# A change to a kernel

A Trainium2 kernel in raw Bass. Each change is traced through the code before it is run; then its result is given, and at the end why.

## The inputs

From the reference program:

~~~python
D_MODEL = 1024
BATCH = 1
SEQ = 256
DEPTH = 1
DEC_BATCH = 1
DEC_SEQ = 1024
PAST_LEN = 512
GRID_W = 64
HEAD_DIM = 64
N_Q_HEADS = 8
N_KV_HEADS = 2
Q_GROUP = N_Q_HEADS // N_KV_HEADS
ATTN_Q_W = N_Q_HEADS * HEAD_DIM
ATTN_KV_W = N_KV_HEADS * HEAD_DIM
Q_BLOCK = 128
ROPE_THETA = 10000.0
DN_HEADS = 8
DN_DK = 64
DN_DV = 64
DN_QK_W = DN_HEADS * DN_DK
DN_V_W = DN_HEADS * DN_DV
DN_CONV = 5
DN_CHUNK = 64
D_FF = -(-8 * D_MODEL // (3 * 256)) * 256
EPS = 1e-6
IN_WIDTHS = (ATTN_Q_W, ATTN_KV_W, ATTN_KV_W, DN_QK_W, DN_QK_W, DN_V_W, DN_V_W,
             2 * DN_HEADS, 2 * DN_HEADS, D_MODEL, D_MODEL)
IN_W = sum(IN_WIDTHS)
kernel_name = 'hybrid_gqa_gdn_prefix_diffusion_step'
_drawn_inputs = setup_inputs
def setup_inputs(seed: int = 0) -> dict:
    key = jax.random.key(seed)
    ks = jax.random.split(key, 32)
    nrm = lambda k, shape, s: jax.random.normal(k, shape, jnp.float32) * s
    dt = jax.random.uniform(ks[13], (DEPTH, 2, DN_HEADS), jnp.float32, 0.001, 0.1)
    return {
        'x_prompt': nrm(ks[0], (BATCH, SEQ, D_MODEL), 1.0),
        'x_sample': nrm(ks[1], (DEC_BATCH, DEC_SEQ, D_MODEL), 1.0),
        'cache_k': nrm(ks[2], (DEC_BATCH, DEPTH, PAST_LEN, N_KV_HEADS, HEAD_DIM), 1.0),
        'cache_v': nrm(ks[3], (DEC_BATCH, DEPTH, PAST_LEN, N_KV_HEADS, HEAD_DIM), 1.0),
        'state_fwd': nrm(ks[4], (DEC_BATCH, DEPTH, DN_HEADS, DN_DK, DN_DV), 0.1),
        'state_bwd': nrm(ks[5], (DEC_BATCH, DEPTH, DN_HEADS, DN_DK, DN_DV), 0.1),
        'c': nrm(ks[6], (DEC_BATCH, D_MODEL), 1.0),
        'c_ctx': nrm(ks[7], (D_MODEL,), 1.0),
        'w_ada': nrm(ks[8], (DEPTH, D_MODEL, 6 * D_MODEL), 0.5 * D_MODEL ** -0.5),
        'b_ada': nrm(ks[9], (DEPTH, 6 * D_MODEL), 0.02),
        'norm1_g': 1.0 + nrm(ks[10], (DEPTH, D_MODEL), 0.1),
        'w_in': nrm(ks[11], (DEPTH, D_MODEL, IN_W), D_MODEL ** -0.5),
        'q_norm_g': 1.0 + nrm(ks[12], (DEPTH, HEAD_DIM), 0.1),
        'k_norm_g': 1.0 + nrm(ks[14], (DEPTH, HEAD_DIM), 0.1),
        'conv_w': nrm(ks[15], (DEPTH, DN_CONV, 2 * DN_QK_W + DN_V_W), DN_CONV ** -0.5),
        'a_log': jnp.log(jax.random.uniform(ks[16], (DEPTH, 2, DN_HEADS), jnp.float32, 1.0, 16.0)),
        'dt_bias': jnp.log(jnp.expm1(dt)),
        'dn_norm_g': 1.0 + nrm(ks[17], (DEPTH, DN_DV), 0.1),
        'w_pa': nrm(ks[18], (DEPTH, ATTN_Q_W, D_MODEL), ATTN_Q_W ** -0.5),
        'w_pb': nrm(ks[19], (DEPTH, DN_V_W, D_MODEL), DN_V_W ** -0.5),
        'w_o': nrm(ks[20], (DEPTH, D_MODEL, D_MODEL), D_MODEL ** -0.5),
        'norm2_g': 1.0 + nrm(ks[21], (DEPTH, D_MODEL), 0.1),
        'w_gate': nrm(ks[22], (DEPTH, D_MODEL, D_FF), D_MODEL ** -0.5),
        'w_up': nrm(ks[23], (DEPTH, D_MODEL, D_FF), D_MODEL ** -0.5),
        'w_down': nrm(ks[24], (DEPTH, D_FF, D_MODEL), D_FF ** -0.5),
    }
def setup_inputs(seed=0):
    import zlib
    import numpy as np
    out = dict(_drawn_inputs(seed))
    spreads = {}
    factors = {'cache_k': 8.0,
     'cache_v': 8.0,
     'state_fwd': 8.0,
     'state_bwd': 28.817,
     'q_norm_g': 8.0,
     'dn_norm_g': 5.401}
    for name, (base, spread) in spreads.items():
        noise = np.random.default_rng([zlib.crc32(name.encode()), seed]).standard_normal(out[name].shape)
        drawn = base * np.exp(spread * noise) if base else spread * noise
        out[name] = jnp.asarray(drawn.astype(out[name].dtype))
    for name, factor in factors.items():
        out[name] = (out[name] * factor).astype(out[name].dtype)
    return out
~~~

## The kernel

This version passes the check below. Parts that the changes do not touch are left out, as marked.

~~~python
from contextlib import ExitStack
import numpy as np
import concourse.bass as bass
from concourse import mybir
F32 = mybir.dt.float32
F32R = mybir.dt.float32r
I32 = mybir.dt.int32
ACT = mybir.ActivationFunctionType
ALU = mybir.AluOpType
AX_X = mybir.AxisListType.X
P = 128
D = 1024
KT = D // P
CTX, LAT = 256, 1024
T = CTX + LAT
NT = T // P
GN = 320
NG = T // GN
FF = 2816
FT = FF // P
# ... lines 21 to 30 left out
PADDED = T + 8
HT = T // 2
# ... lines 33 to 41 left out
def ada_and_norm(nc, io, keep, h_hi, h_lo):
    with ExitStack() as ctx:
        sb = lambda n, s, d=F32: ctx.enter_context(nc.sbuf_tensor(n, s, d))
        sem = lambda n: ctx.enter_context(nc.semaphore(n))
# ... lines 46 to 61 left out
        x_in = [sem(f"x_in{i}") for i in range(NT)]
# ... lines 63 to 96 left out
                sp.dma_start(keep["w_raw"][:, p], io["w_in"][p]).then_inc(keep["w_in_sems"][p], 16)
# ... lines 98 to 234 left out
def split_product(nc, out, w_hi, w_lo, a_hi, a_lo, ks, first=True, last=True):
    for n, k in enumerate(ks):
        for q, (w, a) in enumerate(((w_hi, a_hi), (w_hi, a_lo), (w_lo, a_hi))):
            ins = nc.tensor.matmul(out, w(k), a(k), start=(first and n == 0 and q == 0), stop=(last and n == len(ks) - 1 and q == 2))
    return ins
def in_projection(nc, io, keep, tab, h_hi, h_lo):
    with ExitStack() as ctx:
        sb = lambda n, s, d=F32: ctx.enter_context(nc.sbuf_tensor(n, s, d))
        sem = lambda n: ctx.enter_context(nc.semaphore(n))
        ROWS, DR0 = NT * NH, CONV_TILES + 1
        raw, whi, wlo = keep["w_raw"], keep["w_hi"], keep["w_lo"]
# ... lines 246 to 263 left out
        ps = [ctx.enter_context(nc.psum_tensor(f"proj_ps{i}", [P, 512], F32)) for i in range(8)]
# ... lines 265 to 271 left out
        w_in = keep["w_in_sems"]
        stored = [sem("stored0"), sem("stored1")]
# ... lines 274 to 280 left out
        rows_done, squared, summed, rooted, inverse, rows_scaled, v_rows, cols_done, cols_out = (
# ... lines 282 to 348 left out
        def evacuate(copy, g, t, p, conv, done):
            pieces = segments(g * GN, (g + 1) * GN) if conv else [(g * GN, (g + 1) * GN, 0)]
            src = ps[4 * p + g] if conv else ps[g]
# ... lines 352 to 367 left out
        def _(act):
            cp = lambda o, s: nc.scalar.activation(o, s, ACT.Copy)
            def split_hi(t, p, arrivals, wait=True):
                act.wait_ge(w_in[p], 16 * arrivals)
                if wait:
                    act.wait_ge(group_done, 4 * t - 4)
                cp(whi[:, p], raw[:, p]).then_inc(hi_ready, 1)
# ... lines 375 to 457 left out
        def _(dve):
# ... lines 459 to 494 left out
            def split_lo(t, p, wait=True):
                dve.wait_ge(hi_ready, t + 1)
                if wait:
                    dve.wait_ge(group_done, 4 * t - 4)
                nc.vector.tensor_tensor(wlo[:, p], raw[:, p], whi[:, p].bitcast(F32), ALU.subtract).then_inc(lo_ready, 1)
            def conv(i, first):
                for p in range(2):
# ... lines 502 to 515 left out
                    for c in range(CONV):
                        src = padded[:, p, c:c + PADDED - 4]
# ... lines 518 to 532 left out
            def scaled(j):
# ... lines 534 to 567 left out
        def _(pe):
# ... lines 569 to 624 left out
            def cols(j, n):
# ... lines 626 to 629 left out
                for m in range(4):
                    src = qn(j)[:, m * P:(m + 1) * P] if n == 0 else tile[:, j % 2, m * P:(m + 1) * P]
# ... lines 632 to 658 left out
def delta_scan(nc, io, keep, tab, h_hi, h_lo):
    with ExitStack() as ctx:
        sb = lambda n, s, d=F32: ctx.enter_context(nc.sbuf_tensor(n, s, d))
        sem = lambda n: ctx.enter_context(nc.semaphore("d_" + n))
        H4, NU = 4, 2 * NT
# ... lines 664 to 669 left out
        XB = sb("x_base", [P, 2, NH, P], F32R)
# ... lines 671 to 674 left out
        XX = sb("x_inv", [P, 2, 2, H4, P], F32R)
# ... lines 676 to 684 left out
        A = [ctx.enter_context(nc.psum_tensor(f"bank_A{e}", [P, 512], F32)) for e in range(2)]
# ... lines 686 to 701 left out
        LV = list(range(4, LEVELS))
# ... lines 703 to 709 left out
        half = lambda h: slice(64 * (h % 2), 64 * (h % 2) + 64)
# ... lines 711 to 755 left out
        def _(sp):
            def load_kq(u):
                src = io["delta_t"][tile(u)][:, 1024:2048].rearrange("p (t n) -> p t n", t=2)
                sp.dma_start(kq[:, u % 4], src).then_inc(kq_in[u % 4], 16)
            def load_kv(u):
                src = io["delta_t"][tile(u)][:, 0:1024].rearrange("p (t n) -> p t n", t=2)
                sp.dma_start(kv[:, u % 2], src).then_inc(kv_in[u % 2], 16)
            def load_rows(u):
                for c in range(2):
                    if has(u - 2):
                        sp.wait_ge(e["a_out"], a_index["k", u - 2, c, 1] + 1)
                    src = io["g_rows"][u % 2, tile(u), 4 * c:4 * c + 4].rearrange("h n -> (h n)").partition_broadcast(P)
# ... lines 768 to 916 left out
        def _(act):
            def split_hi(t):
                act.wait_ge(fw_in[t % 2], 16 * (FILL0 // 2 + t // 2 + 1))
                if t >= 2:
                    act.wait_ge(e["fill_ps"], 2 * t - 2)
                nc.scalar.activation(fhi[:, t % 2], fraw[:, t % 2], ACT.Copy).then_inc(e["fill_hi"], 1)
# ... lines 923 to 963 left out
        def _(dve):
            def split_lo(t):
                dve.wait_ge(e["fill_hi"], t)
                nc.vector.tensor_tensor(flo[:, t % 2], fraw[:, t % 2], fhi[:, t % 2].bitcast(F32), ALU.subtract).then_inc(e["fill_lo"], 1)
# ... lines 968 to 997 left out
            def products(k, c):
                dve.wait_ge(e["nb_ready"], 2 * k + c + 1)
                n, d = NTf[:, k % 4, c], DT[:, k % 2, c]
                for odd in range(2):
                    a = a_index["k", k, c, odd]
                    ps = A[a % 2][:].rearrange("p (h t i) -> p h t i", h=2, t=2)
# ... lines 1004 to 1072 left out
        def _(pe):
# ... lines 1074 to 1079 left out
            def fill(u, s):
                for t, g, lo, hi in pieces[u, s]:
# ... lines 1082 to 1088 left out
                    for i in range(lo, hi):
                        k, part = divmod(i, 3)
# ... lines 1091 to 1095 left out
            def recur(u, c):
                if c in (0, 2):
                    operand, done = ((kT, "ks_ps"), None, (qT, "qs_ps"))[c]
# ... lines 1099 to 1135 left out
            def body(u):
                for i, lv in enumerate(LV):
                    src = (lambda x, c, m: XB[:, x, 4 * c + m]) if lv == LV[0] else (lambda x, c, m: XX[:, c, x, m])
# ... lines 1139 to 1197 left out
def gate_and_keys(nc, io, keep, K2, Vs, Qh, Ql):
    with ExitStack() as ctx:
        sb = lambda n, s, d=F32: ctx.enter_context(nc.sbuf_tensor(n, s, d))
        sem = lambda n: ctx.enter_context(nc.semaphore(n))
# ... lines 1202 to 1217 left out
        of = sb("o_fwd", [P, NT, 512])
# ... lines 1219 to 1224 left out
        z_in, z_act, added, squared, summed, small, scaled, o_turned, gated = (
            sem(n) for n in ("z_in", "z_act", "o_added", "o_squared", "o_summed", "o_small", "o_scaled", "o_turned", "o_gated_s"))
        o_in = [sem(f"o_in{j}") for j in range(5)]
        od_out = keep["od_out"]
# ... lines 1229 to 1329 left out
        def _(act):
            cp = lambda o, s: nc.scalar.activation(o, s, ACT.Copy)
# ... lines 1332 to 1374 left out
        def _(dve):
# ... lines 1376 to 1379 left out
            def gate(j):
                dve.wait_ge(o_turned, j + 1)
                if j >= OUT:
                    dve.wait_ge(od_out[j % OUT], 16 * (j // OUT))
# ... lines 1384 to 1417 left out
            step(nc.vector.tensor_tensor(Vs[:, :, :, HD:P], by_head(v[:]), Vs[:, :, :, 0:HD].bitcast(F32), ALU.subtract))
            for j in range(5, NT):
                o_sum(j)
            dve.wait_ge(summed, NT)
# ... lines 1422 to 1425 left out
            for g in range(2):
                for j0 in range(0, KTILES, 4):
                    w = min(4, KTILES - j0) * P
                    dve.wait_ge(k_hi, n + 1)
                    low = K2[64:128, g, j0 * P:j0 * P + w]
                    nc.vector.tensor_tensor(low, t_ps[n % 2][64:128, 0:w], low.bitcast(F32), ALU.subtract).then_inc(k_lo, 1)
                    n += 1
            for c in range(2):
                dve.wait_ge(q_hi, c + 1)
                nc.vector.tensor_tensor(flat(Ql[:, 0, 4 * c:4 * c + 4]), q_ps(1 + c), flat(Qh[:, 0, 4 * c:4 * c + 4]).bitcast(F32), ALU.subtract).then_inc(q_lo, 1)
# ... lines 1436 to 1442 stand in the diff
        LEAD, EARLY, LAG = 7, 4, 2
        SBANKS, SLOTS, HL, UR = 4, 12, 3, 8
        TILES = [(2 + i, CTX, 3, True) for i in range(LAT // P)] + [(i, 0, 1, False) for i in range(CTX // P)]
# ... lines 1446 to 1451 left out
        first_of = [base[4 * t] for t in range(len(TILES))]
# ... lines 1453 to 1477 left out
        names = ("gain_in q_in q_rows q_raw q_squared q_mean q_root q_step dup_done q_hi q_lo scores_done block_maxed neg_max "
                 "exp_done t_done hi_ready lo_ready pv_done inv_ready diag_ready wide_ps wide_ready low_ready high_ready sum_ready out_ready").split()
        e = {n: sem(n) for n in names}
        stored = [sem(f"stored{n}") for n in range(2)]
# ... lines 1482 to 1486 left out
        PREP = {t: first_of[t - 1] - LEAD for t in range(1, len(TILES))}
        PREP[len(TILES) - 1] = PREP[len(TILES) - 2] + 10
        prep_at = lambda p, offset: [t for t in range(1, len(TILES)) if PREP[t] + offset == p]
# ... lines 1490 to 1495 stand in the diff
        def block_of(x):
            u = unit_of[x]
            k = x - base[u]
# ... lines 1499 to 1506 left out
        def exps_slice(u, a, j):
# ... lines 1508 to 1510 left out
            return pf[:, base[u] % SLOTS, a * CTX + j * P:a * CTX + j * P + P]
        @block.sync
        def _(sp):
# ... lines 1514 to 1523 left out
            def store(t):
                row = TILES[t][0]
                sp.wait_ge(e["out_ready"], 4 * t + 4)
                sp.dma_start(io["oa_t"][:, :, row * P:(row + 1) * P].rearrange("m p n -> p m n"), oT[:, t % 2]).then_inc(stored[t % 2], 16)
            for t in range(1, len(TILES)):
# ... lines 1529 to 1540 stand in the diff
            def m_bank(freed, count):
                if m_last:
                    pe.wait_ge(*m_last.pop())
                m_last.append((freed, count))
# ... lines 1545 to 1615 left out
        def _(act):
            cp = lambda o, s: nc.scalar.activation(o, s, ACT.Copy)
            nc.scalar.preload_act_table_set("natural_log_exp_and_others")
            def raw(t):
# ... lines 1620 to 1622 left out
                cp(flat(q0[:]), m_ps[:]).then_inc(e["q_raw"], 1)
# ... lines 1624 to 1628 left out
            def queries_hi(t, c):
                act.wait_ge(e["dup_done"], 2 * t + c - 1)
                cp(flat(Qh[:, t % 3, 4 * c:4 * c + 4]), m_ps[:]).then_inc(e["q_hi"], 1)
# ... lines 1632 to 1643 left out
            def exps_hi(p):
# ... lines 1645 to 1647 left out
                cp(ph[:, p % HL], t_ps[p % 2][:]).then_inc(e["hi_ready"], 1)
            def output_low(u):
# ... lines 1650 to 1652 left out
                cp(flat(low[:, u % 2]), o_ps[64:128, 0:256]).then_inc(e["low_ready"], 1)
            def body(p):
# ... lines 1655 to 1660 left out
                for t in prep_at(p, 1):
                    raw(t)
                for t in prep_at(p, 4):
                    root(t)
                for t in prep_at(p, 14):
# ... lines 1666 to 1671 stand in the diff
            over_heads = lambda a: a.unsqueeze(1).to_broadcast([P, NH, HD])
            twice = lambda a: a.unsqueeze(2).to_broadcast([P, NH, 2, HD])
            both = qd[:].rearrange("p h (r d) -> p h r d", r=2)
            pool.wait_ge(e["gain_in"], 16)
            before = []
            def squares(t):
                pool.wait_ge(e["q_raw"], t)
                nc.gpsimd.tensor_tensor(qt[:], q0[:], q0[:], ALU.mult).then_inc(e["q_squared"], 1)
                before[:] = [(e["q_squared"], t)]
            def queries(t):
                rotary, n = TILES[t][3], steps_to(t)
                pick = lambda a, at: a.rearrange("p h (x i) -> p h x i", x=2)[:, :, :, at:at + 16]
                sin = lambda part: rt[:, 1].rearrange("p (x i) -> p x i", x=2)[:, :, 16 * part:16 * part + 16].unsqueeze(1).to_broadcast([P, NH, 2, 16])
                before[:] = [(e["q_step"], steps_to(t + 1))]
# ... lines 1686 to 1697 left out
                for part in range(2):
                    nc.gpsimd.tensor_tensor(pick(qt[:], 16 * part), pick(q1[:], 16 - 16 * part), sin(part), ALU.mult).then_inc(e["q_step"], 1)
# ... lines 1700 to 1707 left out
            def output(u):
# ... lines 1709 to 1713 left out
                pool.wait_ge(*before.pop())
# ... lines 1715 to 1719 left out
                if t >= 2:
                    pool.wait_ge(stored[t % 2], 16 * (t // 2))
                nc.gpsimd.tensor_tensor(oT[:, t % 2, 2 * g + pr], u_[:, u % 2], invb[:, u % 2], ALU.mult).then_inc(e["out_ready"], 1)
                before[:] = [(e["out_ready"], u + 1)]
            def body(p):
                for u in units_at(p, inv_at):
                    diagonal(u)
                for u in units_at(p, done_at):
                    output(u)
                for t in prep_at(p, 2):
# ... lines 1730 to 1735 stand in the diff
            def mean(t):
                dve.wait_ge(e["q_squared"], t)
                nc.vector.tensor_reduce(st[:, 0], qt[:], AX_X, ALU.add).then_inc(e["q_mean"], 1)
                dve.wait_ge(e["q_mean"], 2 * t - 1)
                nc.vector.tensor_scalar(st[:, 1], st[:, 0], HD * EPS, None, ALU.add).then_inc(e["q_mean"], 1)
            def queries_lo(t, c):
                dve.wait_ge(e["q_hi"], 2 * t + c - 1)
                nc.vector.tensor_tensor(flat(Ql[:, t % 3, 4 * c:4 * c + 4]), m_ps[:], flat(Qh[:, t % 3, 4 * c:4 * c + 4]).bitcast(F32), ALU.subtract).then_inc(e["q_lo"], 1)
# ... lines 1744 to 1755 left out
            def exps_lo(p):
# ... lines 1757 to 1759 left out
                nc.vector.tensor_tensor(pl[:, p % HL], t_ps[p % 2][:], ph[:, p % HL].bitcast(F32), ALU.subtract).then_inc(e["lo_ready"], 1)
# ... lines 1761 to 1780 left out
            def body(p):
# ... lines 1782 to 1792 left out
                    mean(t)
                for t in prep_at(p, 14):
                    queries_lo(t, 0)
# ... lines 1796 to 1809 stand in the diff
def mix_out(nc, io, keep, w, x1, h_hi, h_lo):
    with ExitStack() as ctx:
        tag = "m_"
        sb = lambda n, s, d=F32: ctx.enter_context(nc.sbuf_tensor(tag + n, s, d))
# ... lines 1814 to 1833 stand in the diff
        x1s = (x1a, x1)
        mod, mod_s = keep["mod"], keep["mod_scale"]
        cp = lambda o, s: nc.scalar.activation(o, s, ACT.Copy)
        groups = lambda p, a: ps[p][:, a:a + 2, 0:GN]
        two = lambda a: a.rearrange("p (g n) -> p g n", g=2)
        tok = lambda s: slice(s * HT, (s + 1) * HT)
# ... lines 1840 to 1865 stand in the diff
                s, t = u // N, u % N
                sp.wait_ge(e["lo"], u - 1)
                sp.dma_start(raw[:, u % 2], io["w_mix"][t]).then_inc(w_in[u % 2], 16)
                if t < KT and t >= 2:
# ... lines 1870 to 1880 stand in the diff
                    sp.wait_ge(e["x1_ready"], t + 1)
                    sp.dma_start(io["x1_t"][t], x1a[:, t]).then_inc(e["x_out"], 16)
            for p in range(2):
                sp.wait_ge(e["lo"], NU - 1 + p)
                sp.dma_start(raw[:, p], io["w_up"][p]).then_inc(w["up_in"][p], 16)
            sp.wait_ge(e["x_out"], 16 * KT)
        @block.gpsimd
        def _(pool):
            for n in range(2 * KT):
                pool.wait_ge(e["weighted"], 2 * n + 2)
                nc.gpsimd.tensor_tensor(gate[:, n % 2, 0], gate[:, n % 2, 0], gate[:, n % 2, 1], ALU.add).then_inc(e["summed"], 1)
                pool.wait_ge(e["m_hi"], n + 1)
                nc.gpsimd.tensor_tensor(m_lo[:, n % KT], gate[:, n % 2, 0], m_hi[:, n % KT].bitcast(F32), ALU.subtract).then_inc(e["m_lo"], 1)
        @block.scalar
        def _(act):
            def split_hi(u):
                act.wait_ge(w_in[u % 2], 16 * (u // 2 + 1))
                if u >= 2:
# ... lines 1899 to 1907 stand in the diff
                if m >= 2:
                    act.wait_ge(e["sq_summed"], m - 1)
                nc.scalar.activation(sq[:, m % 2], x1a[:, m], ACT.Square).then_inc(e["x1_sq"], 1)
            def root():
                act.wait_ge(e["norm"], 1)
                nc.scalar.activation(rstd[:, 1], rstd[:, 0], ACT.Sqrt).then_inc(e["norm"], 1)
            def shifted(m):
                act.wait_ge(e["scaled"], m + 1)
# ... lines 1916 to 1929 stand in the diff
                if t < KT:
                    n = s * KT + t
                    act.wait_ge(g_in[n % 2], 32 * (n // 2 + 1))
                    nc.scalar.activation(gate[:, n % 2], gate[:, n % 2], ACT.Sigmoid).then_inc(e["sig"], 1)
                    act.wait_ge(e["summed"], n + 1)
                    cp(m_hi[:, t], gate[:, n % 2, 0]).then_inc(e["m_hi"], 1)
                elif s == 0:
                    split_o(t)
# ... lines 1938 to 1946 left out
        def _(dve):
            def split_lo(u):
                dve.wait_ge(e["hi"], u + 1)
                if u >= 2:
# ... lines 1951 to 1959 stand in the diff
                nc.vector.tensor_scalar(two(rstd[:, 0]), groups(1, 2), 1.0 / D, EPS, ALU.mult, ALU.add).then_inc(e["norm"], 1)
            def inverse():
                dve.wait_ge(e["norm"], 2)
                nc.vector.reciprocal(rstd[:, 0], rstd[:, 1]).then_inc(e["norm"], 1)
                dve.wait_ge(e["norm"], 3)
            def scaled(m):
                if m >= 2:
                    dve.wait_ge(e["h_lo"], m - 1)
                for lo, hi, seg in half_segments(0, 0, HT):
                    last = nc.vector.scalar_tensor_tensor(xs[:, m % 2, lo:hi], x1a[:, m, lo:hi], mod_s[:, 1, m, seg:seg + 1], rstd[:, 0, lo:hi], ALU.mult, ALU.mult)
                last.then_inc(e["scaled"], 1)
            def low(m):
                dve.wait_ge(e["h_hi"], m + 1)
# ... lines 1973 to 1986 stand in the diff
                if s == 0 and t >= KT:
                    split_o(t)
                if NORM0 + 4 <= u < NORM0 + 4 + KT:
                    scaled(u - NORM0 - 4)
                dve.wait_ge(e["done"], u + 1)
                if t < KT:
                    n = s * KT + t
                    dve.wait_ge(e["sig"], n + 1)
                    for b in range(2):
# ... lines 1996 to 2003 stand in the diff
                    last.then_inc(e["x1_ready"], 1)
                if u == NORM0:
                    mean()
# ... lines 2007 to 2011 left out
        def _(pe):
            part = lambda a, g: lambda k: a[:, k, g * GN:(g + 1) * GN]
            of = lambda a, p: lambda k: a[:, p, k]
            def sum_of_squares(m):
                pe.wait_ge(e["x1_sq"], m + 1)
                for g in range(2):
                    last = nc.tensor.matmul(ps[1][:, 2 + g, 0:GN], keep["ones"][:], sq[:, m % 2, g * GN:(g + 1) * GN], start=(m == 0), stop=(m == KT - 1))
                last.then_inc(e["sq_summed"], 1)
            for u in range(NU):
                s, t, p = u // N, u % N, u % 2
                pe.wait_ge(e["lo"], u + 1)
                if u >= 2:
                    v = u - 2
                    if v % N < KT:
                        pe.wait_ge(e["weighted"], 2 * gated(v) + 2)
# ... lines 2027 to 2044 stand in the diff
                if u == NORM0:
                    sum_of_squares(KT - 2)
                    sum_of_squares(KT - 1)
def feed_forward(nc, io, keep, w, x1, h_hi, h_lo):
    with ExitStack() as ctx:
        sb = lambda n, s, d=F32: ctx.enter_context(nc.sbuf_tensor("f_" + n, s, d))
        sem = lambda n: ctx.enter_context(nc.semaphore("f_" + n))
        raw, whi, wlo = w["raw"], w["hi"], w["lo"]
        f_hi = sb("ff_hi", [P, FT, HT], F32R)
        f_lo = sb("ff_lo", [P, FT, HT], F32R)
        sg = sb("silu_gate", [P, 2, HT])
        hf = sb("ff_f32", [P, 2, HT])
        xs, rstd = sg[:, 0], sg[:, 1]
        ps = [ctx.enter_context(nc.psum_tensor(f"f_ps{p}", [P, 4, 512], F32)) for p in range(2)]
        names = "hi lo done sig prod f_hi f_lo y_t".split()
        E = [{n: w["up_" + n] if half == 0 and n in ("hi", "lo") else sem(f"{n}{half}") for n in names} for half in range(2)]
        W_IN = [w["up_in"], [sem(f"w_in{p}") for p in range(2)]]
        STORED = [[sem(f"stored{half}{p}") for p in range(2)] for half in range(2)]
        x1_in = [sem(f"x1_in{p}") for p in range(2)]
        x1_sq, sq_summed, norm, scaled, h_hi_new, h_lo_new = (sem(n) for n in "x1_sq sq_summed norm scaled h_hi h_lo".split())
        block = ctx.enter_context(nc.Block())
        mod, mod_s = keep["mod"], keep["mod_scale"]
        NU = 2 * FT
        PARTS = ((0, 8), (8, 15), (15, 22))
        NS = NU + 3 * KT
        cp = lambda o, s: nc.scalar.activation(o, s, ACT.Copy)
# ... lines 2071 to 2084 left out
        def _(sp):
            def load_part(half, m, c):
# ... lines 2087 to 2089 left out
                sp.dma_start(raw[:, s % 2, 0:b - a], io["w_down"][m][:, a:b]).then_inc(W_IN[half][s % 2], 16)
            def up(half, i, first, last):
                if first and half:
                    for t in range(2):
                        sp.wait_ge(E[0]["lo"], NS - 1 + t)
                        sp.dma_start(raw[:, t], io["w_up"][t]).then_inc(W_IN[1][t], 16)
# ... lines 2096 to 2141 left out
        def _(act):
            def split_hi(half, t, slot, arrivals, nk=KT, wait=True):
                act.wait_ge(W_IN[half][slot], 16 * arrivals)
                if wait:
                    act.wait_ge(E[half]["done"], t - 1)
                elif half:
                    act.wait_ge(E[0]["done"], NS - 1 + t)
                cp(whi[:, slot, 0:nk], raw[:, slot, 0:nk]).then_inc(E[half]["hi"], 1)
# ... lines 2150 to 2192 left out
        def _(dve):
            def split_lo(half, t, slot, nk=KT, wait=True):
                dve.wait_ge(E[half]["hi"], t + 1)
                if wait:
                    dve.wait_ge(E[half]["done"], t - 1)
                elif half:
                    dve.wait_ge(E[0]["done"], NS - 1 + t)
                nc.vector.tensor_tensor(wlo[:, slot, 0:nk], raw[:, slot, 0:nk], whi[:, slot, 0:nk].bitcast(F32), ALU.subtract).then_inc(E[half]["lo"], 1)
# ... lines 2201 to 2233 left out
            def down(half, m):
# ... lines 2235 to 2242 left out
                dve.wait_ge(E[half]["done"], NU + 3 * m + 3)
# ... lines 2244 to 2249 left out
                for g in range(2):
                    for lo, hi, seg in half_segments(half, g * GN, (g + 1) * GN):
                        src = hf[:, q, lo:hi] if half == 0 else x1[:, m, lo:hi]
# ... lines 2253 to 2259 left out
        def _(pe):
            part = lambda a, g: lambda k: a[:, k, g * GN:(g + 1) * GN]
            of = lambda a, p, k0=0: lambda k: a[:, p, k - k0]
            def up(half, i, first, last):
                e = E[half]
                for q in range(2):
                    f = 2 * i + q
                    for u in range(2):
                        pe.wait_ge(e["lo"], 2 * f + u + 1)
                        if not first:
                            pe.wait_ge(e["sig"] if u == 0 else e["prod"], f - 1)
# ... lines 2271 to 2276 left out
                        ins.then_inc(e["done"], 1)
            def sum_of_squares(n):
                pe.wait_ge(x1_sq, n + 1)
                for g in range(2):
                    ins = nc.tensor.matmul(ps[0][:, 2 + g, 0:GN], keep["ones"][:], sg[:, n % 2, g * GN:(g + 1) * GN], start=(n == 0), stop=(n == KT - 1))
                ins.then_inc(sq_summed, 1)
            def down(half, m):
# ... lines 2284 to 2286 left out
                for c, (a, b) in enumerate(PARTS):
                    s = NU + 3 * m + c
# ... lines 2289 to 2294 left out
                    for g in range(2):
                        ins = split_product(nc, ps[q][:, g, 0:GN], of(whi, s % 2, a), of(wlo, s % 2, a), part(f_hi, g), part(f_lo, g), range(a, b), first=(c == 0), last=(c == 2))
                    ins.then_inc(e["done"], 1)
                    if half == 0:
# ... lines 2299 to 2313 stand in the diff
        sb = lambda n, s, d=F32: ctx.enter_context(nc.sbuf_tensor(n, s, d))
        keep = {
            "ident": sb("ident_sb", [P, P]),
            "mod": sb("mod", [P, 48, 2]),
            "mod_scale": sb("mod_scale", [P, 2, KT, 2]),
            "bg": sb("beta_gate_cols", [P, NT, 32]),
            "ones": sb("ones_sb", [P, P]),
# ... lines 2321 to 2326 stand in the diff
            tab = c0.enter_context(nc.sbuf_tensor("scalar_table", [P, 2, NT, SCW], F32))
            h_hi = [c0.enter_context(nc.sbuf_tensor("h_hi0", [P, KT, HT], F32R))]
            h_lo = [c0.enter_context(nc.sbuf_tensor("h_lo0", [P, KT, HT], F32R))]
            keep["w_raw"] = c0.enter_context(nc.sbuf_tensor("w_raw", [P, 2, KT, P], F32))
            keep["w_hi"] = c0.enter_context(nc.sbuf_tensor("w_hi", [P, 2, KT, P], F32R))
            keep["w_lo"] = c0.enter_context(nc.sbuf_tensor("w_lo", [P, 2, KT, P], F32R))
            with ExitStack() as c1:
                h_hi.append(c1.enter_context(nc.sbuf_tensor("h_hi1", [P, KT, HT], F32R)))
                h_lo.append(c1.enter_context(nc.sbuf_tensor("h_lo1", [P, KT, HT], F32R)))
                keep["c_act"] = c1.enter_context(nc.sbuf_tensor("c_silu", [P, KT, 2], F32))
                keep["b_ada"] = c1.enter_context(nc.sbuf_tensor("b_ada_sb", [P, 48], F32))
                keep["gains"] = c1.enter_context(nc.sbuf_tensor("norm_gains", [P, 2, KT], F32))
                ada_and_norm(nc, io, keep, h_hi, h_lo)
                in_projection(nc, io, keep, tab, h_hi, h_lo)
            with ExitStack() as c2:
                sb2 = lambda n, s, d=F32: c2.enter_context(nc.sbuf_tensor(n, s, d))
# ... lines 2343 to 2350 stand in the diff
def constants():
    i = np.arange(P)
    tri = (i[:, None] <= i[None, :]).astype(np.float32)
# ... lines 2354 to 2387 left out
        "w_in": tiles_of(w[:, cols]),
# ... lines 2389 to 2396 left out
        "w_mix": np.concatenate([tiles_of(np.concatenate([a["w_pa"][0], a["w_pb"][0]], 0)), tiles_of(a["w_o"][0])], 0),
# ... lines 2398 to 2409 left out
    io = {n: nc.dram_tensor(f"{n}_dram", a.shape, mybir.dt.from_np(a.dtype), kind="ExternalInput").ap() for n, a in data.items()}
    for n, shape in SCRATCH.items():
        io[n] = nc.dram_tensor(n, shape, F32, kind="Internal").ap()
    for n, shape in RESULTS.items():
        io[n] = nc.dram_tensor(f"{n}_out", shape, F32, kind="ExternalOutput").ap()
# ... lines 2415 to 2420 left out
~~~

## The check

Each version is built for the chip and then run in the instruction-level simulator with its race detector on. The run must end, and the outputs must be finite and agree with the reference within bounds. A version can fail by a data race, a semaphore race, a deadlock, NaN or inf, wrong values, a read of memory that it has not written, or a refusal by the build. The simulator fills memory that was never written with NaN and refuses most reads of bytes that still belong to an earlier tile. The race detector takes semaphore waits and drains, with what follows from them, as order. Queue order serves between TensorE's matmuls and transposes, except in the row-tile case below; on another engine it does not order a compute instruction's write after an earlier compute instruction's read, whatever the distance. It also counts as data races, when nothing orders them, two engines on one PSUM bank and 32-partition quadrant, reads included; two matmuls from different row tiles of one tiling mode into one bank and quadrant; and two Pool instructions in which different Q7 cores both read or both write the same 16 partitions, the cores being counted from each operand's start partition. A wait on an engine's compute instruction covers its earlier compute instructions. Most reads of SBUF or PSUM bytes last written under another tensor's name are refused, padding included.

## Change 1, to the kernel above

~~~diff
--- before.py
+++ after.py
@@ -1436,7 +1436,7 @@
             dve.wait_ge(z_act, 4)
             for j in range(NT):
                 gate(j)
-def attend(nc, io, keep, K2, Vs, Qh, Ql):
+def attend(nc, io, keep, w, K2, Vs, Qh, Ql):
     with ExitStack() as ctx:
         sb = lambda n, s, d=F32: ctx.enter_context(nc.sbuf_tensor("t_" + n, s, d))
         sem = lambda n: ctx.enter_context(nc.semaphore("t_" + n))
@@ -1490,6 +1490,11 @@
         inv_at = lambda u: base[u] + 2 if per_unit(UNITS[u][0]) > 1 else base[u] - 1
         units_at = lambda p, at: [u for u in range(len(UNITS)) if at(u) == p]
         done_at = lambda u: base[u + 1] - 1 + LAG
+        MERGE_TILE = 5
+        EARLY_K = (4, 5, 6, 7, 0, 1, 2, 3)
+        early = lambda a, n: a[:, EARLY_K[n], (0 if n < 4 else CTX):HT]
+        o_split_at = lambda p: [n for n in range(KT) if first_of[MERGE_TILE] + 12 + 8 * n == p]
+        w_split_at = lambda p: [k for k in range(2) if first_of[MERGE_TILE] + 82 + 8 * k == p]
         def positions(body):
             for p in range(-LEAD, NP_ + LAG + 3):
                 body(p)
@@ -1529,12 +1534,23 @@
                 load(t)
                 if t >= 2:
                     store(t - 2)
+                if t == MERGE_TILE:
+                    for n in keep["od_out"]:
+                        sp.wait_ge(n, 16 * (NT // 5))
+                    for n in range(2):
+                        sp.wait_ge(stored[n], 16 * len([v for v in range(3) if v % 2 == n]))
+                    for k in range(4):
+                        sp.dma_start(w["x1a"][:, 4 + k], io["od_t"][k][:, 0:HT]).then_inc(w["early_in"], 16)
+                    for k in range(4):
+                        sp.dma_start(w["x1a"][:, k, CTX:HT], io["oa_t"][k][:, CTX:HT]).then_inc(w["early_in"], 16)
+                    for k in range(2):
+                        sp.dma_start(w["raw"][:, k], io["w_mix"][k]).then_inc(w["w_in"][k], 16)
             store(len(TILES) - 2)
             store(len(TILES) - 1)
             for n in range(2):
                 sp.wait_ge(stored[n], 16 * (len(TILES) // 2))
-            for n in keep["od_out"]:
-                sp.wait_ge(n, 16 * (NT // 5))
+            for k in range(4):
+                sp.dma_start(w["x1a"][:, k, 0:CTX], io["oa_t"][k][:, 0:CTX]).then_inc(w["o_in"], 16)
         @block.tensor
         def _(pe):
             m_last = []
@@ -1666,6 +1682,12 @@
                     queries_hi(t, 0)
                 for t in prep_at(p, 16):
                     queries_hi(t, 1)
+                for n in o_split_at(p):
+                    act.wait_ge(w["early_in"], 128)
+                    cp(early(w["o_hi"], n), early(w["x1a"], n)).then_inc(w["early_hi"], 1)
+                for k in w_split_at(p):
+                    act.wait_ge(w["w_in"][k], 16)
+                    cp(w["hi"][:, k], w["raw"][:, k]).then_inc(w["split_hi"], 1)
             positions(body)
         @block.gpsimd
         def _(pool):
@@ -1730,6 +1752,14 @@
                     squares(t)
                 for t in prep_at(p, 5):
                     queries(t)
+                for n in o_split_at(p):
+                    pool.wait_ge(w["early_hi"], n + 1)
+                    nc.gpsimd.tensor_tensor(early(w["o_lo"], n), early(w["x1a"], n), early(w["o_hi"], n).bitcast(F32), ALU.subtract).then_inc(w["early_lo"], 1)
+                    before[:] = [(w["early_lo"], n + 1)]
+                for k in w_split_at(p):
+                    pool.wait_ge(w["split_hi"], k + 1)
+                    nc.gpsimd.tensor_tensor(w["lo"][:, k], w["raw"][:, k], w["hi"][:, k].bitcast(F32), ALU.subtract).then_inc(w["split_lo"], 1)
+                    before[:] = [(w["split_lo"], k + 1)]
             positions(body)
         @block.vector
         def _(dve):
@@ -1796,14 +1826,18 @@
                 for t in prep_at(p, 16):
                     queries_lo(t, 1)
             positions(body)
-def attention(nc, io, keep):
+def attention(nc, io, keep, w, weights, merge):
     with ExitStack() as ctx:
         K2 = ctx.enter_context(nc.sbuf_tensor("keys_hi_lo", [P, 2, KEYS], F32R))
         Vs = ctx.enter_context(nc.sbuf_tensor("values_hi_lo", [P, KTILES, 2, P], F32R))
         Qh = ctx.enter_context(nc.sbuf_tensor("q_hi2", [P, 3, NH, P], F32R))
         Ql = ctx.enter_context(nc.sbuf_tensor("q_lo2", [P, 3, NH, P], F32R))
         gate_and_keys(nc, io, keep, K2, Vs, Qh, Ql)
-        attend(nc, io, keep, K2, Vs, Qh, Ql)
+        sb = lambda on, n, s, d=F32: on.enter_context(nc.sbuf_tensor("mf_" + n, s, d, side="right"))
+        w["raw"], w["hi"], w["lo"] = sb(weights, "w_raw", [P, 2, KT, P]), sb(weights, "w_hi", [P, 2, KT, P], F32R), sb(weights, "w_lo", [P, 2, KT, P], F32R)
+        w["o_hi"], w["o_lo"] = sb(merge, "o_hi", [P, KT, HT], F32R), sb(merge, "o_lo", [P, KT, HT], F32R)
+        w["x1a"] = sb(merge, "x1_first", [P, KT, HT])
+        attend(nc, io, keep, w, K2, Vs, Qh, Ql)
 HJ = HT // P
 def half_segments(half, lo, hi):
     return [(a - half * HT, b - half * HT, s) for a, b, s in segments(half * HT + lo, half * HT + hi)]
@@ -1814,20 +1848,19 @@
         sem = lambda n: ctx.enter_context(nc.semaphore(tag + n))
         raw, whi, wlo = w["raw"], w["hi"], w["lo"]
         ring = sb("o_and_norm", [P, 4, HT])
-        o_hi = sb("o_hi", [P, KT, HT], F32R)
-        o_lo = sb("o_lo", [P, KT, HT], F32R)
+        o_hi, o_lo, x1a = w["o_hi"], w["o_lo"], w["x1a"]
         m_hi = sb("merged_hi", [P, KT, HT], F32R)
         m_lo = sb("merged_lo", [P, KT, HT], F32R)
-        x1a = sb("x1_first", [P, KT, HT])
         gate = sb("gates", [P, 2, 2, HT])
         sq, rstd, xs = ring[:, 2:4], ring[:, 2:4], ring[:, 0:2]
         ps = [ctx.enter_context(nc.psum_tensor(f"{tag}ps{p}", [P, 4, 512], F32)) for p in range(2)]
-        w_in = [sem(f"w_in{p}") for p in range(2)]
+        w_in = w["w_in"]
         g_in = [sem(f"g_in{p}") for p in range(2)]
-        o_in = [sem(f"o_in{p}") for p in range(4)]
+        o_in = [sem(f"o_late{p}") for p in range(2)]
         x_in = [sem(f"x_in{s}") for s in range(2)]
-        names = "x_out hi lo o_split o_split_lo done sig weighted summed m_hi m_lo x1_ready x1_sq sq_summed norm scaled h_hi h_lo".split()
+        names = "x_out o_split o_split_lo done sig weighted summed m_hi m_lo x1_ready x1_sq sq_summed norm scaled h_hi h_lo".split()
         e = {n: sem(n) for n in names}
+        e["hi"], e["lo"] = w["split_hi"], w["split_lo"]
         block = ctx.enter_context(nc.Block())
         N = 2 * KT
         NU = 2 * N
@@ -1840,26 +1873,26 @@
         gated = lambda u: u // N * KT + min(u % N, KT)
         mixed = lambda u: u // N * KT + max(u % N - KT, 0)
         NORM0 = N
-        o_raw = lambda n: x1a[:, n] if n < KT else ring[:, n % 2]
-        o_sem = lambda n: (o_in[n // 4], 64) if n < KT else (o_in[2 + n % 2], 16 * ((n - KT) // 2) + 16)
+        o_raw = lambda n: ring[:, n % 2]
+        splits_to = lambda n: 4 + n - KT
         @block.sync
         def _(sp):
             def load_o(n):
                 s, k = n // KT, n % KT
                 src = io["oa_t"][k] if k < 4 else io["od_t"][k - 4]
                 if n >= KT + 2:
-                    sp.wait_ge(e["o_split_lo"], n - 1)
-                sp.dma_start(o_raw(n), src[:, tok(s)]).then_inc(o_sem(n)[0], 16)
+                    sp.wait_ge(e["o_split_lo"], splits_to(n - 1))
+                sp.dma_start(o_raw(n), src[:, tok(s)]).then_inc(o_in[n % 2], 16)
+            def load_x(half, k):
+                if half == 0:
+                    sp.wait_ge(e["o_split_lo"], 4)
+                sp.dma_start(x1s[half][:, k], io["x_t"][k, :, tok(half)]).then_inc(x_in[half], 16)
             def load_gates(n):
                 s, t = n // KT, n % KT
                 if n >= 2:
                     sp.wait_ge(e["m_lo"], n - 1)
                 sp.dma_start(gate[:, n % 2, 0], io["proj_t"][10 + t, :, tok(s)]).then_inc(g_in[n % 2], 16)
                 sp.dma_start(gate[:, n % 2, 1], io["proj_t"][18 + t, :, tok(s)]).then_inc(g_in[n % 2], 16)
-            sp.dma_start(raw[:, 0], io["w_mix"][0]).then_inc(w_in[0], 16)
-            for n in range(KT):
-                load_o(n)
-            sp.dma_start(raw[:, 1], io["w_mix"][1]).then_inc(w_in[1], 16)
             for n in range(2):
                 load_gates(n)
             for u in range(2, NU):
@@ -1870,11 +1903,10 @@
                     load_gates(s * KT + t)
                 if s == 0 and KT + 2 <= t < KT + 4:
                     load_gates(t - 2)
-                if s == 0 and t in (4, KT + 4):
-                    half = t // KT
-                    if half == 0:
-                        sp.wait_ge(e["o_split_lo"], KT)
-                    sp.dma_start(x1s[half][:], io["x_t"][:, :, tok(half)].rearrange("m p n -> p m n")).then_inc(x_in[half], 16)
+                if s == 0 and 3 <= t < 3 + KT:
+                    load_x(0, t - 3)
+                if u >= KT + 4 and u < 2 * KT + 4:
+                    load_x(1, u - KT - 4)
                 if s == 0 and t >= KT:
                     load_o(t)
                 if s == 1 and t < KT:
@@ -1899,9 +1931,8 @@
                     act.wait_ge(e["done"], u - 1)
                 cp(whi[:, u % 2], raw[:, u % 2]).then_inc(e["hi"], 1)
             def split_o(n):
-                act.wait_ge(*o_sem(n))
-                if n >= KT:
-                    act.wait_ge(e["done"], KT)
+                act.wait_ge(o_in[n % 2], 16 * ((n - KT) // 2) + 16)
+                act.wait_ge(e["done"], KT)
                 cp(o_hi[:, n % KT], o_raw(n)).then_inc(e["o_split"], 1)
             def squares(m):
                 act.wait_ge(e["x1_ready"], m + 1)
@@ -1916,14 +1947,14 @@
                 for lo, hi, seg in half_segments(0, 0, HT):
                     last = nc.scalar.activation(h_hi[:, m, lo:hi], xs[:, m % 2, lo:hi], ACT.Identity, bias=mod[:, 24 + m, seg:seg + 1])
                 last.then_inc(e["h_hi"], 1)
-            split_hi(0)
-            for k in range(KT):
-                split_o(k)
+            act.wait_ge(w["o_in"], 64)
+            for k in range(4):
+                cp(o_hi[:, k, 0:CTX], x1a[:, k, 0:CTX]).then_inc(e["o_split"], 1)
             for u in range(NU):
                 s, t = u // N, u % N
-                if u + 1 < NU:
+                if 2 <= u + 1 < NU:
                     split_hi(u + 1)
-                else:
+                elif u:
                     act.wait_ge(w["up_in"][0], 16)
                     act.wait_ge(e["done"], NU - 1)
                     cp(whi[:, 0], raw[:, 0]).then_inc(w["up_hi"], 1)
@@ -1951,9 +1982,8 @@
                     dve.wait_ge(e["done"], u - 1)
                 nc.vector.tensor_tensor(wlo[:, u % 2], raw[:, u % 2], whi[:, u % 2].bitcast(F32), ALU.subtract).then_inc(e["lo"], 1)
             def split_o(n):
-                dve.wait_ge(e["o_split"], n + 1)
-                if n >= KT:
-                    dve.wait_ge(e["done"], KT)
+                dve.wait_ge(e["o_split"], splits_to(n + 1))
+                dve.wait_ge(e["done"], KT)
                 nc.vector.tensor_tensor(o_lo[:, n % KT], o_raw(n), o_hi[:, n % KT].bitcast(F32), ALU.subtract).then_inc(e["o_split_lo"], 1)
             def mean():
                 dve.wait_ge(e["sq_summed"], KT)
@@ -1973,14 +2003,14 @@
                 for lo, hi, seg in half_segments(0, 0, HT):
                     last = nc.vector.scalar_tensor_tensor(h_lo[:, m, lo:hi], xs[:, m % 2, lo:hi], mod[:, 24 + m, seg:seg + 1], h_hi[:, m, lo:hi].bitcast(F32), ALU.add, ALU.subtract)
                 last.then_inc(e["h_lo"], 1)
-            split_lo(0)
-            for k in range(KT):
-                split_o(k)
+            for k in range(4):
+                dve.wait_ge(e["o_split"], k + 1)
+                nc.vector.tensor_tensor(o_lo[:, k, 0:CTX], x1a[:, k, 0:CTX], o_hi[:, k, 0:CTX].bitcast(F32), ALU.subtract).then_inc(e["o_split_lo"], 1)
             for u in range(NU):
                 s, t = u // N, u % N
-                if u + 1 < NU:
+                if 2 <= u + 1 < NU:
                     split_lo(u + 1)
-                else:
+                elif u:
                     dve.wait_ge(w["up_hi"], 1)
                     dve.wait_ge(e["done"], NU - 1)
                     nc.vector.tensor_tensor(wlo[:, 0], raw[:, 0], whi[:, 0].bitcast(F32), ALU.subtract).then_inc(w["up_lo"], 1)
@@ -1996,8 +2026,7 @@
                         nc.vector.tensor_tensor(two(gate[:, n % 2, b]), groups(u % 2, 2 * b), two(gate[:, n % 2, b]), ALU.mult).then_inc(e["weighted"], 1)
                 else:
                     m = t - KT
-                    if m == 0:
-                        dve.wait_ge(x_in[s], 16)
+                    dve.wait_ge(x_in[s], 16 * (m + 1))
                     for g in range(2):
                         for lo, hi, seg in half_segments(s, g * GN, (g + 1) * GN):
                             last = nc.vector.scalar_tensor_tensor(x1s[s][:, m, lo:hi], ps[u % 2][:, g, lo - g * GN:hi - g * GN], mod[:, 16 + m, seg:seg + 1], x1s[s][:, m, lo:hi], ALU.mult, ALU.add)
@@ -2027,18 +2056,23 @@
                     else:
                         pe.wait_ge(e["x1_ready"], mixed(v) + 1)
                 if t < KT:
-                    for b in range(2):
+                    for b in (range(2) if u else (1, 0)):
                         if u == NORM0 + 1 and b == 1:
                             pe.wait_ge(e["norm"], 1)
-                        if t == 0:
-                            pe.wait_ge(e["o_split_lo"], s * KT + 4 * b + 4)
+                        if u == 0 and b == 1:
+                            pe.wait_ge(w["early_lo"], KT)
+                        elif t == 0:
+                            pe.wait_ge(e["o_split_lo"], s * KT + 4 * b + 4 - 4 * s)
                         for g in range(2):
                             last = split_product(nc, ps[p][:, 2 * b + g, 0:GN], of(whi, p), of(wlo, p), part(o_hi, g), part(o_lo, g), range(4 * b, 4 * b + 4))
                 else:
                     if t == KT:
+                        pe.wait_ge(e["m_lo"], s * KT + KT - 1)
+                        for g in range(2):
+                            split_product(nc, ps[p][:, g, 0:GN], of(whi, p), of(wlo, p), part(m_hi, g), part(m_lo, g), range(KT - 1), last=False)
                         pe.wait_ge(e["m_lo"], s * KT + KT)
                     for g in range(2):
-                        last = split_product(nc, ps[p][:, g, 0:GN], of(whi, p), of(wlo, p), part(m_hi, g), part(m_lo, g), range(KT))
+                        last = split_product(nc, ps[p][:, g, 0:GN], of(whi, p), of(wlo, p), part(m_hi, g), part(m_lo, g), range(KT - 1 if t == KT else 0, KT), first=(t > KT))
                 last.then_inc(e["done"], 1)
                 if s == 0 and t >= KT + 2:
                     sum_of_squares(t - KT - 2)
@@ -2299,15 +2333,15 @@
                         for n in SUMS_AT.get((m, c), ()):
                             sum_of_squares(n)
             phases(pe, up, down)
-def merge_and_ffn(nc, io, keep):
+def merge_and_ffn(nc, io, keep, w, merge):
     with ExitStack() as ctx:
         sb = lambda n, s, d=F32: ctx.enter_context(nc.sbuf_tensor("mf_" + n, s, d))
-        w = {"raw": sb("w_raw", [P, 2, KT, P]), "hi": sb("w_hi", [P, 2, KT, P], F32R), "lo": sb("w_lo", [P, 2, KT, P], F32R)}
         w["up_in"] = [ctx.enter_context(nc.semaphore(f"up_in{p}")) for p in range(2)]
         w["up_hi"], w["up_lo"] = (ctx.enter_context(nc.semaphore(n)) for n in ("up_hi", "up_lo"))
         x1 = sb("x1_second", [P, KT, HT])
         h_hi, h_lo = sb("h2_hi", [P, KT, HT], F32R), sb("h2_lo", [P, KT, HT], F32R)
         mix_out(nc, io, keep, w, x1, h_hi, h_lo)
+        merge.close()
         feed_forward(nc, io, keep, w, x1, h_hi, h_lo)
 def build(nc, io):
     with ExitStack() as ctx:
@@ -2321,6 +2355,8 @@
         }
         keep["w_in_sems"] = [ctx.enter_context(nc.semaphore(f"w_in{p}")) for p in range(2)]
         keep["od_out"] = [ctx.enter_context(nc.semaphore(f"od_out{j}")) for j in range(5)]
+        one = lambda n: ctx.enter_context(nc.semaphore("m_" + n))
+        keep["merge"] = {n: one(n) for n in ("split_hi", "split_lo", "early_in", "early_hi", "early_lo", "o_in")} | {"w_in": [one(f"w_in{p}") for p in range(2)]}
         keep["first_sem"] = ctx.enter_context(nc.semaphore("first_sem"))
         with ExitStack() as c0:
             keep["tri"] = c0.enter_context(nc.sbuf_tensor("tri_sb", [P, 2, P], F32))
@@ -2343,8 +2379,9 @@
                 keep["offdiag"] = sb2("offdiag_sb", [P, P])
                 keep["levels"] = sb2("levels_sb", [P, LEVELS - 4, 2, P])
                 delta_scan(nc, io, keep, tab, h_hi[0], h_lo[0])
-        attention(nc, io, keep)
-        merge_and_ffn(nc, io, keep)
+        with ExitStack() as merge, ExitStack() as weights:
+            attention(nc, io, keep, keep["merge"], weights, merge)
+            merge_and_ffn(nc, io, keep, keep["merge"], merge)
 def tiles_of(w):
     k, n = w.shape
     return np.ascontiguousarray(w.reshape(k // P, P, n // P, P).transpose(2, 1, 0, 3))
~~~

### Trace

1. Hunks in order.
- `attend` takes `w`.
- It adds `MERGE_TILE = 5`, `early`, `o_split_at` (offsets 12 to 68) and `w_split_at` (offsets 82 and 90).
- SP at tile 5 waits on `od_out` and `stored`. It then loads parts of `x1a` (`early_in`) and `raw` (`w_in`). At the end it loads columns 0:256 (`o_in`).
- Act splits into `o_hi` and `hi`, and Pool into `o_lo` and `lo`.
- `attention` allocates `raw/hi/lo` and `o_hi/o_lo/x1a` on the right side.
- `mix_out` drops its own first loads and the splits of units 0 and 1. It takes `e["hi"]` and `e["lo"]` from `w`, renumbers `o_split`, and loads x by slice on `x_in`.
- PE takes b=1 first at u=0, and splits the first mix product at `KT - 1`.
- `merge.close()` precedes `feed_forward`, and the new semaphores live in `keep["merge"]`.

2. SP at t=5. Stores 0 to 3 have been issued. `stored[0]` is waited to 32 (tiles 0 and 2) and `stored[1]` to 16 (tile 1). Could tile 3's store fill the 16? Store 3 follows `out_ready >= 16`, and Pool wrote tile 3 only after `pool.wait_ge(stored[t % 2], 16 * (t // 2))`, which is `stored[1] >= 16` with only store 1 issued. That wait closes it. Columns 256:640 are rows 2, 3 and 4, the three stored tiles. `od_out` is waited to 32 before `od_t` is read.

3. `early_in` gets eight DMAs of 16, and `act.wait_ge(w["early_in"], 128)` takes the full total. `early` for n<4 picks k=4..7 with columns 0:640. For n>=4 it picks k=0..3 with 256:640. These are the regions loaded. Every byte is written under the names later read; columns 0:256 of k=0..3 arrive by `o_in`, waited to 64.

4. Pool's subtracts read and write SBUF from partition 0 on all operands, so each core stays on its own partitions. Replacing `before` with a later Pool instruction's count still covers the earlier ones.

5. Space in `mix_out`: 24576 (weights) + 61440 (`o_hi`, `o_lo`, `x1a`) + 20480 + 40960 + 10240 + 40960 + 10240 = 208896 bytes, plus 2816 printed in `keep`, gives 211712 of about 212992. The same tensors were live at this point before the change, so this total does not grow. During `attend` the sum cannot be formed, since its declarations are left out. `merge` was allocated after `weights` on the right and closes first, so the freed range adjoins the free middle.

6. When do the weight splits run? `w_split_at` places k=0 at `first_of[5] + 82` and k=1 at `first_of[5] + 90`. Bodies run for `range(-LEAD, NP_ + LAG + 3)`. The lines defining `base` and `NP_` are left out, so the counts are derived from the printed shapes.
- A tile has four units (`base[4 * t]`, `4 * t + 4`). A unit writes one [128, 128] slice of `oT`, which is two heads of 64.
- Latent tiles carry `(2 + i, CTX, 3, True)`. Read as a start and a block count, three blocks of 512 keys from CTX are 1536, exactly PAST_LEN + LAT.
- Each position handles one 512-wide block: `cp(ph[:, p % HL], t_ps[p % 2][:])`. Two heads times three blocks give 6 positions per unit. `SLOTS = 12` holds two such units.
- A context unit has two heads of 256 keys, one block, matching `a * CTX + j * P`.

7. With these counts a latent tile takes 24 positions, so `first_of[5]` = 120. `NP_` = 8·24 + 2·4 = 200. The last body is p = 200 + 2 + 3 - 1 = 204. The o splits run at 132, 140, ..., 188, all inside. Weight split k=0 runs at 202. Weight split k=1 falls at 210, which no engine visits. After `attend`, `split_hi` and `split_lo` would both stand at 1.

8. Does `mix_out` make up the missing split? At u=0, Act's `2 <= u + 1` is false and `elif u` is false. At u=1 it calls `split_hi(2)`. The removed `split_hi(0)` and ordinary `split_hi(1)` have no other replacement. PE at u=0 passes `lo >= 1` and finishes. PE at u=1 waits for `lo >= 2`.
- DVE at u=1 runs `split_lo(2)`, which waits for `hi >= 3`. Act's `split_hi(2)` raises `hi` only to 2.
- Act's `split_hi(3)` needs `w_in[1] >= 32`. SP issues that load at u=3, after `sp.wait_ge(e["lo"], u - 1)`, that is `lo >= 2`. It also needs `done >= 2`, from PE's u=1.
- So PE, DVE, Act and SP wait in a ring.

9. The x slices: `load_x` puts eight DMAs on one semaphore, and DVE waits `x_in[s] >= 16 * (m + 1)`. Is slice m then landed? SP issues slice k at u=k+3 after `lo >= u - 1`, with no wait on the previous slice. Around u=8 several are in flight. The Trainium skill's DMA page says that two DMAs in flight sharing one semaphore can meet such a count before the first has landed; completion is not FIFO on an issuing engine. Unless something else orders slice 0 before DVE's wait, slice 1's increments can help meet the wait for slice 0: a possible semaphore race. It is met only from u=8, and with `lo` stuck at 1, SP never reaches the u=3 load.

10. The PE changes: with b=1 first at u=0, `early_lo >= 8` covers k=4..7, and b=0 waits `o_split_lo >= 4`. For s=1 the count 8 + 4b + 4 - 4 matches `splits_to`. The split mix product keeps `start` on k=0 and `stop` on k=7, each g in its own bank. These close. `load_x(0, k)` overwrites `x1a` after `o_split_lo >= 4`, which follows both readers.

11. Weighing: one fault and one possible fault stand. The second weight split at position 210 lies past the last body at 204, leaving `lo` short and stopping `mix_out` at its second unit; this is certain on every schedule if the derived count of 6 positions per latent unit holds. The `x_in` semaphore race, if there is one, comes later and would be the failure if the position count were larger. The forecast is a deadlock, with the semaphore race as the main alternative.

Verdict before the run: it deadlocks (chance of passing: 13 in 100).

### Result

The version deadlocked.

~~~text
DeadlockException: Deadlock detected!
simulate(): machine quiescent with 53 timeline(s) still parked — deadlock:
  core 0 I-20608: parked on SemWait { wait: SyncWait { sync_type: semaphore, id: 108, ant_name: Some("m_split_lo"), wait_mode: sem_ge_imm, wait_value: Some(2), wait_reg: None }, receive_overhead_ns: 0 }
  core 0 I-20770: parked on SemWait { wait: SyncWait { sync_type: semaphore, id: 156, ant_name: Some("m_weighted"), wait_mode: sem_ge_imm, wait_value: Some(4), wait_reg: None }, receive_overhead_ns: 35 }
  core 0 I-20846: parked on SemWait { wait: SyncWait { sync_type: semaphore, id: 155, ant_name: Some("m_summed"), wait_mode: sem_ge_imm, wait_value: Some(2), wait_reg: None }, receive_overhead_ns: 8 }
[cut]
~~~

## Trying a fix

Steps 7 and 8 found this fault. The cut message shows waits for `m_split_lo` 2, `m_weighted` 4 and `m_summed` 2, so unit 0 finished and unit 1's weights were never split. Offset 90 must move inside the bodies. Step 9's `x_in` race, if it is one, needs ordered loads too.

~~~diff
--- before.py
+++ after.py
@@ -1495,5 +1495,5 @@
         early = lambda a, n: a[:, EARLY_K[n], (0 if n < 4 else CTX):HT]
         o_split_at = lambda p: [n for n in range(KT) if first_of[MERGE_TILE] + 12 + 8 * n == p]
-        w_split_at = lambda p: [k for k in range(2) if first_of[MERGE_TILE] + 82 + 8 * k == p]
+        w_split_at = lambda p: [k for k in range(2) if first_of[MERGE_TILE] + 74 + 8 * k == p]
         def positions(body):
             for p in range(-LEAD, NP_ + LAG + 3):
@@ -1887,4 +1887,6 @@
                 if half == 0:
                     sp.wait_ge(e["o_split_lo"], 4)
+                if k:
+                    sp.wait_ge(x_in[half], 16 * k)
                 sp.dma_start(x1s[half][:, k], io["x_t"][k, :, tok(half)]).then_inc(x_in[half], 16)
             def load_gates(n):
~~~

Offsets 74 and 82 follow the last o split at 68, and 82 was reached in the failing run, so both weight splits run and `split_lo` reaches 2. Each x slice now starts after the previous slices' full count, so no later increment can help meet an earlier wait. SP's new wait depends only on its own loads, so it adds no ring. The remaining risk is a fault in `mix_out` beyond unit 1 that the deadlock hid. Chance of passing: 84 in 100.

The patched version passed the check.

The run confirms that both weight splits now happen; it was not run on a chip. The patch cures the fault and keeps both splits early. "Offset 90 must move" is too strong: `mix_out` could split unit 1 instead, with `if 2 <= u + 1 < NU:` widened on both Act and DVE; that was not run. The `x_in` hunk was not tested alone, so its need is not proven by the check. "Needs ordered loads" is too strong as well: one semaphore for each slice would also keep the counts apart. It gives up the overlap among x slices.

## Why change 1 failed

The rule comes from the code: an increment scheduled at a position outside the range of `positions` is never emitted. Before the change `mix_out` made every split itself, unit 0 by `split_hi(0)` and `split_lo(0)` and each later one under `if u + 1 < NU:`, so its counts depended on no position in `attend`. A chip would hang too: the Trainium skill's page on debugging hangs lists unsatisfiable semaphore waits as a cause.

The trace in hindsight. The forecast was right. Step 7 decided it; step 8 confirmed that `mix_out` had no replacement. Step 8 leaves out that Act parks earlier than `split_hi(3)`: in u=1 it stops on the wait for `m_summed`. So the ring that step 8 names is not the one that closes: DVE waits for Act on `hi`, Act for Pool on `m_summed`, and Pool for DVE on `m_weighted`, while PE and SP wait behind DVE on `lo`.

Steps 6 and 7 rest on counts derived because the `base` and `NP_` lines are left out. The result agrees: one split ran, the other did not.

No run shows the semaphore race of step 9. By the Trainium skill's DMA page, counts from DMAs in flight on one semaphore can mix. The patched version rules that out for the x slices: slice k is issued only after `x_in[half]` has reached 16 * k, so each later increment is ordered after those that an earlier wait counted.

To carry over. When work is scheduled at a computed position inside an unrolled loop, compare every scheduled position with the ends of the loop's range. Where one falls outside, its work and its increment are missing, and a later wait that counts that increment needs another source for it.
